# A change to a kernel

A Trainium2 kernel in raw Bass. Each change is traced through the code before it is run; then its result is given, and at the end why.

## The inputs

From the reference program:

~~~python
D_MODEL = 1024
BATCH = 1
SEQ = 1024
DEPTH = 1
DEC_BATCH = 8
DEC_SEQ = 8
PAST_LEN = 4096
PAGE_SIZE = 128
N_HEADS = 8
HEAD_DIM = 64
N_KV_HEADS = 2
GROUP = N_HEADS // N_KV_HEADS
ATTN_DIM = N_HEADS * HEAD_DIM
KV_DIM = N_KV_HEADS * HEAD_DIM
N_IDX_HEADS = 4
IDX_DIM = 64
TOPK_MAX = 256
CONV_DIM = D_MODEL - ATTN_DIM
CONV_WIDTH = 3
MIX_DIM = ATTN_DIM + CONV_DIM
D_FF = 2816
PLE_DIM = 256
ROPE_THETA = 10000.0
RMS_EPS = 1e-6
Q_BLOCK = 128
_SPLITS = (ATTN_DIM, KV_DIM, KV_DIM, N_IDX_HEADS * IDX_DIM, IDX_DIM, N_IDX_HEADS, CONV_DIM, CONV_DIM, CONV_DIM)
PROJ_DIM = ATTN_DIM + 2 * KV_DIM + N_IDX_HEADS * IDX_DIM + IDX_DIM + N_IDX_HEADS + 3 * CONV_DIM
kernel_name = 'hybrid_dsa_shortconv_macaron_step'
_drawn_inputs = setup_inputs
def setup_inputs(seed: int = 0) -> dict:
    key = jax.random.key(seed)
    ks = jax.random.split(key, 32)
    f32 = jnp.float32
    n_pages = PAST_LEN // PAGE_SIZE
    n_pool = (DEC_BATCH * n_pages * 5) // 4
    def nrm(k, shape, scale):
        return jax.random.normal(k, shape, f32) * scale
    def gain(k, shape):
        return 1.0 + 0.05 * jax.random.normal(k, shape, f32)
    page_table = jax.random.permutation(ks[0], n_pool)[:DEC_BATCH * n_pages].reshape(DEC_BATCH, n_pages).astype(jnp.int32)
    return {
        'x_prompt': nrm(ks[1], (BATCH, SEQ, D_MODEL), 1.0),
        'x_sample': nrm(ks[2], (DEC_BATCH, DEC_SEQ, D_MODEL), 1.0),
        'cache_k': nrm(ks[3], (DEPTH, n_pool, PAGE_SIZE, N_KV_HEADS, HEAD_DIM), 1.0),
        'cache_v': nrm(ks[4], (DEPTH, n_pool, PAGE_SIZE, N_KV_HEADS, HEAD_DIM), 1.0),
        'cache_idx_k': nrm(ks[5], (DEPTH, n_pool, PAGE_SIZE, IDX_DIM), 1.0),
        'state_conv': nrm(ks[6], (DEPTH, DEC_BATCH, CONV_WIDTH - 1, CONV_DIM), 1.0),
        'page_table': page_table,
        'p_prompt': nrm(ks[7], (DEPTH, BATCH, SEQ, PLE_DIM), 1.0),
        'p_sample': nrm(ks[8], (DEPTH, DEC_BATCH, DEC_SEQ, PLE_DIM), 1.0),
        'g_ffn1': gain(ks[9], (DEPTH, D_MODEL)),
        'w1_gate': nrm(ks[10], (DEPTH, D_MODEL, D_FF), D_MODEL ** -0.5),
        'w1_up': nrm(ks[11], (DEPTH, D_MODEL, D_FF), D_MODEL ** -0.5),
        'w1_down': nrm(ks[12], (DEPTH, D_FF, D_MODEL), D_FF ** -0.5),
        'g_mix': gain(ks[13], (DEPTH, D_MODEL)),
        'w_in': nrm(ks[14], (DEPTH, D_MODEL, PROJ_DIM), D_MODEL ** -0.5),
        'conv_w': nrm(ks[15], (DEPTH, CONV_WIDTH, CONV_DIM), CONV_WIDTH ** -0.5),
        'w_out': nrm(ks[16], (DEPTH, MIX_DIM, D_MODEL), MIX_DIM ** -0.5),
        'g_ffn2': gain(ks[17], (DEPTH, D_MODEL)),
        'w2_gate': nrm(ks[18], (DEPTH, D_MODEL, D_FF), D_MODEL ** -0.5),
        'w2_up': nrm(ks[19], (DEPTH, D_MODEL, D_FF), D_MODEL ** -0.5),
        'w2_down': nrm(ks[20], (DEPTH, D_FF, D_MODEL), D_FF ** -0.5),
        'g_ple': gain(ks[21], (DEPTH, D_MODEL)),
        'w_ple_gate': nrm(ks[22], (DEPTH, D_MODEL, D_MODEL), D_MODEL ** -0.5),
        'w_ple_proj': nrm(ks[23], (DEPTH, PLE_DIM, D_MODEL), PLE_DIM ** -0.5),
        'g_final': gain(ks[24], (D_MODEL,)),
    }
def setup_inputs(seed=0):
    import zlib
    import numpy as np
    out = dict(_drawn_inputs(seed))
    spreads = {}
    factors = {'g_ffn2': 3.735, 'g_ple': 7.362}
    for name, (base, spread) in spreads.items():
        noise = np.random.default_rng([zlib.crc32(name.encode()), seed]).standard_normal(out[name].shape)
        drawn = base * np.exp(spread * noise) if base else spread * noise
        out[name] = __import__('jax').numpy.asarray(drawn.astype(out[name].dtype))
    for name, factor in factors.items():
        out[name] = (out[name] * factor).astype(out[name].dtype)
    return out
~~~

## The kernel

This version passes the check below. Parts that the changes do not touch are left out, as marked.

~~~python
import numpy as np
import concourse.bass as bass
from concourse import mybir
from contextlib import ExitStack
f32, f32r, bf16, i32 = mybir.dt.float32, mybir.dt.float32r, mybir.dt.bfloat16, mybir.dt.int32
ALU, ACT, AX = mybir.AluOpType, mybir.ActivationFunctionType, mybir.AxisListType
D, FF = 1024, 2816
SEQ, NB, DT = 1024, 8, 8
T = SEQ + NB * DT
KT, FT = D // 128, FF // 128
PAIRS = FT // 2
PAST, PAGE = 4096, 128
PAGES = PAST // PAGE
NPOOL = NB * PAGES * 5 // 4
TOPK = 256
HALF = PAST // 2
HW = HALF + DT
# ... lines 18 to 25 left out
POOL_LO = [kt for kt in range(KT) if kt not in DVE_LO.values()]
# ... lines 27 to 43 left out
        yield "head", c, 0
        if c:
            yield "sums", c - 1, 0
        yield "rest", c, 0
        if c:
            yield "spread", c - 1, 0
            for kt in range(KT):
                yield "scale", c - 1, kt
    yield "sums", 2, 0
    yield "spread", 2, 0
    for kt in range(KT):
        yield "scale", 2, kt
def first_norm():
    for c in range(3):
        for m in range(KT):
            yield "down", c, m
        yield "sums", c, 0
        yield "spread", c, 0
        for kt in range(KT):
            yield "scale", c, kt
def program(nc, x_in, consts_in, ident_in, sel_in, wg_in, ptab_in, rope_in, w_gu, w_d, w_ring, w_pp,
            idx_pages, kv_pages, p_in, y_out, k_out, v_out, ik_out, conv_out, x_spill, idx_flat):
    ctx = ExitStack()
    with ctx:
        def at(name, shape, dt, offset):
            return nc.alloc_sbuf_tensor_at(name, shape, dt, offset=16512 + offset)
        def sem(name):
            return ctx.enter_context(nc.semaphore(name))
        ones = at("ones", [128, 128], f32, 0)
        consts = at("consts", [128, 64], f32, 512)
        eps = at("eps", [128, 1], f32, 768)
        zero = at("zero", [128, 1], f32, 800)
        ident = at("ident", [128, 2, 128], f32, 832)
        tri = ident[:, 1, :]
        sel = at("sel", [128, NB, 64], bf16, 1856)
        conv_st = at("conv_st", [128, 4, NB, 2], f32, 2880)
        iw = at("iw", [128, 9, 4], f32, 3136)
        conv_new = at("conv_new", [128, 4, 18], f32, 3296)
        ptab = at("ptab", [1, NB * PAGES], i32, 3584)
        mx = at("mx", [128, 2], f32, 4640)
        nb = at("nb", [128, 2], f32, 4672)
        rs = at("rs", [128, 2], f32, 4704)
        ri = at("ri", [128, 2], f32, 4736)
        mx9 = at("mx9", [64, 2, 9], f32, 4768)
        cnt = at("cnt", [128, 8], f32, 4896)
        cstmp = at("cstmp", [128, 2, NB, 2], f32, 4928)
        wgt = at("wgt", [128, 2, 128], f32, 5056)
        x = at("x", [128, KT, T], f32, 6144)
        convf = at("convf", [128, 4, T], f32, 6144)
        tb = [at(f"tb{i}", [128, T], f32, 23552 + 4352 * i) for i in range(4)]
        attn = at("attn", [128, 4, T], f32, 23552)
        xn_hi = at("xn_hi", [128, KT, T], f32r, 40960)
        xn_lo = at("xn_lo", [128, KT, T], f32r, 75776)
        h_hi = at("h_hi", [128, 2, T], f32r, 135168)
        h_lo = at("h_lo", [128, 2, T], f32r, 143872)
        gu_hi = [at(f"gu_hi{s}", [128, 2, KT, 128], f32r, o) for s, o in enumerate((168960, 110592))]
        gu_lo = [at(f"gu_lo{s}", [128, 2, KT, 128], f32r, o) for s, o in enumerate((177152, 118784))]
        raw_gu = at("raw_gu", [128, 2, KT, 128], f32, 126976)
        d_hi = at("d_hi", [128, 2, D], f32r, 152576)
        d_lo = at("d_lo", [128, 2, D], f32r, 160768)
        raw_d = at("raw_d", [128, D], f32, 185344)
        silu = at("silu", [128, 3, 364], f32, 189440)
        hf = at("hf", [128, 3, 364], f32, 193824)
        sq_low = [at(f"sq_low{kt}", [128, T], f32, 135168 + 4352 * kt if kt < 7 else 198208) for kt in range(KT)]
        sq_high = [at(f"sq_high{kt}", [128, T], f32, 168960 + 4352 * kt) for kt in range(KT)]
        sq_last = [at(f"sq_last{kt}", [128, T], f32, 152576 + 4352 * kt) for kt in range(KT)]
        sq = [sq_low, sq_high, sq_low, sq_high, sq_last]
        diag = at("diag", [128, 3, 128], f32, 206848)
        ssq = at("ssq", [128, T], f32, 208384)
        rstd = at("rstd", [128, 2, 2, 3], f32, 6080)
        wi_hi = [at(f"wi_hi{s}", [128, KT, 128], f32r, 110592 + 4096 * s) for s in range(2)]
        wi_lo = [at(f"wi_lo{s}", [128, KT, 128], f32r, 118784 + 4096 * s) for s in range(2)]
        wraw = [at(f"wraw{s}", [128, KT, 128], f32, 126976 + 4096 * s) for s in range(2)]
        rope = at("rope", [128, 2, T], f32, 135168)
        qT = at("qT", [128, 4, T], f32, 143872)
        kT = at("kT", [128, T], f32, 161280)
        iqT = at("iqT", [128, 2, T], f32, 165632)
        ikT = at("ikT", [128, T], f32, 174336)
        iwT = at("iwT", [128, T], f32, 187136)
        V = at("V", [128, 8, 128], f32, 178688)
# ... lines 124 to 131 stand in the diff
        room = at("room", [128, 6], f32, 4672)
        keep = at("keep", [128, 6], i32, 4704)
        thr = at("thr", [128, 6], i32, 4736)
        cand = at("cand", [128, 6], i32, 4768)
        bit_i = at("bit_i", [128, 6], i32, 4896)
        ties = at("ties", [128, 1024], mybir.dt.float16, 207616)
        iqbd = at("iqbd", [128, 4, 64], f32, 209664)
        ikn = at("ikn", [128, 4, DT], f32, 210688)
        Wm = at("Wm", [128, 2, 64], f32, 210816)
        WT = at("WT", [128, 2, 128], f32, 211328)
        kn = at("kn", [128, NB * DT], f32, 212352)
        idxp = [at(f"idxp{s}", [128, 4, 512], f32, 40960 + 8192 * s) for s in range(2)]
# ... lines 144 to 149 stand in the diff
        s_reached, s_other, s_bit_f, s_keep, s_thr, s_cand, s_bit_i = small
        smask = at("smask", [128, HW], bf16, 96384)
        qbd = at("qbd", [128, NB, 64], f32, 100512)
        vn = at("vn", [DT, NB, 128], f32, 102560)
        dg = at("dg", [128, 2, 128], f32, 5056)
        kT_hi = at("kT_hi", [128, SEQ], f32r, 165632)
        kT_lo = at("kT_lo", [128, SEQ], f32r, 169728)
        qb_hi = [at(f"qb_hi{s}", [128, 4, 128], f32r, 53760 + 2048 * s) for s in range(2)]
        qb_lo = [at(f"qb_lo{s}", [128, 4, 128], f32r, 57856 + 2048 * s) for s in range(2)]
        inv = at("inv", [128, 128], f32, 53248)
        inv_s = at("inv_s", [128, 64], f32, 209664)
        Sx = [at("Sx0", [128, 1024], f32, 205568), at("Sx1", [128, 1024], f32, 40960)]
        PT = [at("PT0", [128, 8, 128], f32, 45056), at("PT1", [128, 8, 128], f32, 49152)]
        Sa = [at(f"Sa{s}", [64, NS], f32, 40960 + 16416 * s) for s in range(2)]
        K_hi = at("K_hi", [128, PAGES, 128], f32r, 73792)
        PTa = [at(f"PTa{s}", [128, 8, 64], f32, 90688 + 2048 * s) for s in range(2)]
        kvr = [at(f"kvr{s}", [128, PAGES, 256], f32r, 110592 + 32768 * s) for s in range(3)]
        qs_hi = at("qs_hi", [128, NB, 64], f32r, 209920)
        qs_lo = at("qs_lo", [128, NB, 64], f32r, 100512)
        kn_hi = at("kn_hi", [128, NB * DT], f32r, 211968)
        kn_lo = at("kn_lo", [128, NB * DT], f32r, 212352)
        kv = [at(f"kv{s}", [128, PAGES, 256], f32, 110592 + 32768 * s) for s in range(3)]
        pe_raw = at("pe_raw", [128, 2, T], f32, 152576)
        pe_hi = at("pe_hi", [128, 2, T], f32r, 135168)
        pe_lo = at("pe_lo", [128, 2, T], f32r, 143872)
        pp_raw = [at(f"pp_raw{s}", [128, 2, 128], f32, 198208 + 1024 * s) for s in range(2)]
        pp_hi = [at(f"pp_hi{s}", [128, 2, 128], f32r, 200256 + 1024 * s) for s in range(2)]
        pp_lo = [at(f"pp_lo{s}", [128, 2, 128], f32r, 202304 + 1024 * s) for s in range(2)]
        y = at("y", [128, KT, T], f32, 40960)
        ps = ctx.enter_context(nc.psum_tensor("ps", [128, 8, 512], f32))
        gain = lambda k, kt: consts[:, k * KT + kt:k * KT + kt + 1]
        tap = lambda j, w: consts[:, 40 + 3 * j + w:41 + 3 * j + w]
        causal8 = consts[64:128, 52:60]
        def block_cols(b):
            o = 128 * (b * (b + 1) // 2)
            return scores[:, o:o + 128 * (b + 1)]
        def halves(u):
            return 1 if u // 8 < 4 else 2
        def logits(u):
            k = halves(u)
            return ps[:, 2 * (u % 2):2 * (u % 2) + k, 0:128 * (u // 8 + 1) // k]
        def bit_unit(j):
            return 1 + 7 * j // 4
        x_loaded = [sem(f"x_loaded{c}") for c in range(3)]
        consts_loaded, sel_loaded, sel_ready, memset_done = sem("consts_loaded"), sem("sel_loaded"), sem("sel_ready"), sem("memset_done")
        sq_done, ssq_done, sums_done, rms_done, recip_done = sem("sq_done"), sem("ssq_done"), sem("sums_done"), sem("rms_done"), sem("recip_done")
        diag_done, spread_done, xnf_done, xn_hi_done = sem("diag_done"), sem("spread_done"), sem("xnf_done"), sem("xn_hi_done")
        xn_pool, xn_dve = sem("xn_pool"), sem("xn_dve")
        F = []
        for f in range(2):
            F.append({n: sem(f"ffn{f}_{n}") for n in (
                "gu_loaded", "d_loaded", "gu_hi_done", "gu_ready", "d_hi_done", "d_ready", "gate_done", "up_done",
                "silu_done", "hmul_done", "h_hi_done", "h_ready", "down_done", "acc_done")})
        idx_gathered, x_spilled, rope_loaded = sem("idx_gathered"), sem("x_spilled"), sem("rope_loaded")
        wi_loaded = [sem(f"wi_loaded{s}") for s in range(2)]
        wi_hi_done, wi_ready, z_done, z_free = sem("wi_hi_done"), sem("wi_ready"), sem("z_done"), sem("z_free")
        iw_out, iw_done, iw_copied = sem("iw_out"), sem("iw_done"), sem("iw_copied")
        rope_step, rope_dve = sem("rope_step"), sem("rope_dve")
        rope_pstep, rope_pool, conv_step, conv_summed, conv_done = sem("rope_pstep"), sem("rope_pool"), sem("conv_step"), sem("conv_summed"), sem("conv_done")
        idx_mm, idx_relu, idx_acc = sem("idx_mm"), sem("idx_relu"), sem("idx_acc")
        prep_zero, prep_dve, wt_done, wm_t, wm_ready = sem("prep_zero"), sem("prep_dve"), sem("wt_done"), sem("wm_t"), sem("wm_ready")
        kn_ready, qbd_zero, qbd_ready, s0_pad = sem("kn_ready"), sem("qbd_zero"), sem("qbd_ready"), sem("s0_pad")
        v_t, v_copied = sem("v_t"), sem("v_copied")
        idx_loaded = [sem(f"idx_loaded{s}") for s in range(2)]
        si_mm, si_relu, si_w, si_evac = sem("si_mm"), sem("si_relu"), sem("si_w"), sem("si_evac")
        top_step, hits_done = sem("top_step"), sem("hits_done")
        qk_done, inv_done, smax_done, nb_done, exp_done, ri_done, dg_done = sem("qk_done"), sem("inv_done"), sem("smax_done"), sem("nb_done"), sem("exp_done"), sem("ri_done"), sem("dg_done")
        tr_done, pt_done, pv_done, o_done = sem("tr_done"), sem("pt_done"), sem("pv_done"), sem("o_done")
        att_hi_done, k_split, q_split, qs_split, K_split = sem("att_hi_done"), sem("k_split"), sem("q_split"), sem("qs_split"), sem("K_split")
        bit_step, bit_ready, thr_step, cand_done, half_counted, s_counted = sem("bit_step"), sem("bit_ready"), sem("thr_step"), sem("cand_done"), sem("half_counted"), sem("s_counted")
        stop_step, smask_ready = sem("stop_step"), sem("smask_ready")
        kv_loaded = [sem(f"kv_loaded{s}") for s in range(3)]
        s_mm, s_evac, s_mx, s_nb, s_exp, s_ri, s_norm = sem("s_mm"), sem("s_evac"), sem("s_mx"), sem("s_nb"), sem("s_exp"), sem("s_ri"), sem("s_norm")
        s_tr, s_pt, s_pvg, s_pv, s_inv, s_o = sem("s_tr"), sem("s_pt"), sem("s_pvg"), sem("s_pv"), sem("s_inv"), sem("s_o")
        x_back, mix_hi, mixa_ready, mixc_ready, wo_added = [sem(f"x_back{j}") for j in range(4)], sem("mix_hi"), sem("mixa_ready"), sem("mixc_ready"), sem("wo_added")
        pe_loaded, pe_hi_done, pe_ready = sem("pe_loaded"), sem("pe_hi_done"), sem("pe_ready")
        pp_loaded = [sem(f"pp_loaded{s}") for s in range(2)]
        pp_hi_done, pp_ready = sem("pp_hi_done"), sem("pp_ready")
        pg_done, pj_done, sig_done, pmul_done, ple_done = sem("pg_done"), sem("pj_done"), sem("sig_done"), sem("pmul_done"), sem("ple_done")
        stored = sem("stored")
# ... lines 230 to 244 left out
        def add_square(eng, k, c, m):
# ... lines 246 to 251 left out
            eng.tensor_tensor(ssq[:, o:o + n], (sq[k][0] if m == 1 else ssq)[:, o:o + n], sq[k][m][:, o:o + n], ALU.add).then_inc(ssq_done, 1)
# ... lines 253 to 257 left out
        def _(sp):
# ... lines 259 to 270 left out
            def ffn_loads(f, i, beside):
                with sp.Fori(0, 2) as s:
# ... lines 273 to 276 left out
                with sp.Fori(0, 2) as s:
# ... lines 278 to 282 left out
            with sp.Fori(0, NB) as i:
                ffn_loads(0, i, True)
            with sp.Fori(NB, PAIRS) as i:
# ... lines 286 to 313 left out
            def kv_load(b):
                with sp.Fori(0, PAGES // 16) as j:
# ... lines 316 to 339 left out
            with sp.Fori(0, PAIRS) as i:
# ... lines 341 to 358 left out
        def _(pool):
# ... lines 360 to 370 left out
            def ffn(f):
                s_ = F[f]
                pool.drain().then_inc(s_["gu_ready"], 1)
                pool.drain().then_inc(s_["d_ready"], 1)
                def split_gu(i, s):
                    pool.wait_ge(s_["gu_loaded"], i * 32 + 16 * (s + 1))
                    pool.wait_ge(s_["up_done"], i * 6 + (3 * s + 1))
                    nc.gpsimd.tensor_tensor(gu_hi[s][:, :, :, :], raw_gu[:, :, :, :], zero[:, :].unsqueeze(2).unsqueeze(3).to_broadcast([128, 2, KT, 128]), ALU.add).then_inc(s_["gu_hi_done"], 1)
                    pool.wait_ge(s_["gu_hi_done"], i * 2 + (s + 1))
                    nc.gpsimd.tensor_tensor(gu_lo[s][:, :, :, :], raw_gu[:, :, :, :], gu_hi[s][:, :, :, :].bitcast(f32), ALU.subtract).then_inc(s_["gu_ready"], 1)
                def split_d(i):
                    pool.wait_ge(s_["down_done"], i * 24 + W_READY)
                    for s in range(2):
                        pool.wait_ge(s_["d_loaded"], i * 32 + 16 * (s + 1))
                        nc.gpsimd.tensor_tensor(d_hi[:, s, :], raw_d[:, :], zero[:, :].to_broadcast([128, D]), ALU.add).then_inc(s_["d_hi_done"], 1)
# ... lines 386 to 394 left out
                with pool.Fori(1, PAIRS) as i:
# ... lines 396 to 413 left out
            for t in range(T_K, N_IN):
                if t + 2 < N_IN:
                    ring_lo(t + 2)
                if t in range(T_K, T_V):
# ... lines 418 to 422 left out
                    g.tensor_tensor(z[:, :], z[:, :], rope[:, 0, :], ALU.mult)
                    step(g.tensor_tensor(zs[:, :], zs[:, :], rope[:, 1, :], ALU.mult), rope_pstep, rsteps)
                    g.tensor_tensor(dst, z[:, :], zs[:, :], ALU.add).then_inc(rope_pool, 1)
# ... lines 426 to 428 left out
                if t >= T_CONV and (t - T_CONV) % 3 == 1:
# ... lines 430 to 434 left out
                    st(g.tensor_tensor(u[:, :], u[:, :], a[:, :], ALU.mult))
                    g.tensor_copy(conv_new[:, j, 0:2], u[:, SEQ - 2:SEQ])
                    g.tensor_copy(conv_new[:, j, 2:18].rearrange("p (b t) -> p b t", t=2), us(u)[:, :, DT - 2:DT])
                    for lag in (1, 2):
                        g.tensor_scalar(cstmp[:, lag - 1, :, :], conv_st[:, j, :, :], tap(j, 2 - lag), None, ALU.mult)
                    g.tensor_scalar(yb[:, :], u[:, :], tap(j, 2), None, ALU.mult)
                    for lag in (1, 2):
                        st(g.tensor_scalar(a[:, :], u[:, :], tap(j, 2 - lag), None, ALU.mult))
                        g.tensor_tensor(yb[:, lag:SEQ], yb[:, lag:SEQ], a[:, 0:SEQ - lag], ALU.add)
                        g.tensor_tensor(us(yb)[:, :, lag:DT], us(yb)[:, :, lag:DT], us(a)[:, :, 0:DT - lag], ALU.add)
                        st(g.tensor_tensor(us(yb)[:, :, 0:lag], us(yb)[:, :, 0:lag], cstmp[:, lag - 1, :, 2 - lag:2], ALU.add))
                    pool.drain().then_inc(conv_summed, 1)
                if t >= T_CONV and (t - T_CONV) % 3 == 2:
                    pool.wait_ge(z_free, 3 * t + 3)
                    g.tensor_tensor(convf[:, j, :], yb[:, :], cb[:, :], ALU.mult).then_inc(conv_done, 1)
            pool.wait_ge(z_done, 3 * N_IN)
            g.memset(S0[0:64, HALF:HW], NEG).then_inc(s0_pad, 1)
# ... lines 452 to 460 left out
            def split(hi, lo, raw, zeros, done):
                g.tensor_tensor(hi, raw, zeros, ALU.add).then_inc(att_hi_done, 1)
# ... lines 463 to 468 left out
            def sample_bit(j):
                pool.wait_ge(s_counted, j + 1)
                sb(g.tensor_tensor(s_other[:, :], s_reached[:, :], s_other[:, :], ALU.add))
                if j == 0:
                    sb(g.tensor_scalar(s_thr[:, :], s_other[:, :], TOPK - 0.5, -1.0, ALU.is_lt, ALU.mult))
                else:
                    sb(g.tensor_scalar(s_keep[:, :], s_other[:, :], TOPK - 0.5, s_bit_f[:, :], ALU.is_ge, ALU.mult))
                sb(g.tensor_scalar(s_bit_f[:, :], s_bit_f[:, :], 0.5, None, ALU.mult))
# ... lines 477 to 481 left out
            g.memset(s_cand[:, :].bitcast(f32), 0.0).then_inc(bit_ready, 1)
# ... lines 483 to 519 left out
        def _(act):
# ... lines 521 to 539 left out
            def ffn(f):
                s_ = F[f]
                normed(act, 2 * f, 2)
                with act.Fori(0, PAIRS) as i:
# ... lines 544 to 629 left out
            for kc in range(9):
# ... lines 631 to 638 left out
                A(S0[64 * half:64 * half + 64, o:o + n], ps[64 * half:64 * half + 64, 4 + kc % 2, 0:n], ACT.Copy).then_inc(si_evac, 1)
# ... lines 640 to 650 left out
            for u in range(65):
                if u < 64:
                    n = 128 * (u // 8 + 1)
                    act.wait_ge(nb_done, u + 1)
                    A(Sx[u % 2][:, 0:n], Sx[u % 2][:, 0:n], ACT.Exp, bias=nb[:, u % 2:u % 2 + 1], scale=0.125,
                      accum_out=rs[:, u % 2:u % 2 + 1]).then_inc(exp_done, 1)
                if u >= 1:
                    G = pt_evac(u - 1, G)
            for b in range(NB):
                act.wait_ge(s_nb, b + 1)
                A(Sa[b % 2][:, :], Sa[b % 2][:, :], ACT.Exp, bias=nb[0:64, b % 2:b % 2 + 1], scale=0.125,
                  accum_out=rs[0:64, b % 2:b % 2 + 1]).then_inc(s_exp, 1)
# ... lines 663 to 720 left out
        def _(dve):
            v = nc.vector
            dve.wait_ge(consts_loaded, 16 * 5)
            def norm(k, order, add):
                for what, c, m in order:
                    o, n = CH[c]
                    if what in ("down", "rest"):
                        if k:
                            add(c, m)
# ... lines 730 to 737 left out
                    elif what == "sums":
# ... lines 739 to 741 left out
                        for j in range(3):
                            last = v.tensor_scalar(diag[:, j, :], ident[:, 0, :], rstd[:, c % 2, 1, j:j + 1], None, ALU.mult)
                        last.then_inc(diag_done, 1)
                    elif what == "scale":
                        dve.wait_ge(spread_done, 3 * k + c + 1)
                        out = sq[k][m][:, o:o + n] if k < 4 else y[:, m, o:o + n]
                        v.scalar_tensor_tensor(out=out, in0=x[:, m, o:o + n], scalar=gain(k, m),
                                               in1=ps[:, 3 + c, 0:n], op0=ALU.mult, op1=ALU.mult).then_inc(xnf_done, 1)
# ... lines 750 to 753 left out
            def ffn(f):
                s_ = F[f]
                dve.drain().then_inc(s_["acc_done"], 2)
                def product(i, s, c):
# ... lines 758 to 761 left out
                    v.tensor_tensor(ps[:, 3 + c, 0:n], silu[:, c, 0:n], ps[:, 3 + c, 0:n], ALU.mult).then_inc(s_["hmul_done"], 1)
# ... lines 763 to 769 left out
                def add(i, c, m):
                    o, n = CH[c]
                    dve.wait_ge(s_["down_done"], i * 24 + (W_READY + 8 * c + m + 1))
                    v.scalar_tensor_tensor(out=x[:, m, o:o + n], in0=ps[:, 6 + m % 2, 0:n], scalar=0.5,
                                           in1=x[:, m, o:o + n], op0=ALU.mult, op1=ALU.add).then_inc(s_["acc_done"], 1)
                def add_beside(i, c, j, s, h):
                    product(j, s, h)
                    for m in range(KT):
                        add(i, c, m)
                    low(j, s, h)
                for c in range(3):
                    h_part(0, 0, c)
                with dve.Fori(0, PAIRS - 1) as i:
                    h_part(i, 1, 0)
                    add_beside(i, 0, i, 1, 1)
                    add_beside(i, 1, i, 1, 2)
                    add_beside(i, 2, i + 1, 0, 0)
                    h_part(i + 1, 0, 1)
                    h_part(i + 1, 0, 2)
                for c in range(3):
                    h_part(PAIRS - 1, 1, c)
                norm(2 * f + 1, ffn_tail(), lambda c, m: add(PAIRS - 1, c, m))
            count = {}
            def step(ins, s):
                count[id(s)] = count.get(id(s), 0) + 1
                ins.then_inc(s, 1)
                dve.wait_ge(s, count[id(s)])
            dve.drain().then_inc(F[0]["hmul_done"], 3)
            dve.drain().then_inc(F[0]["h_ready"], 3)
            norm(0, first_norm(), None)
            dve.wait_ge(sel_ready, 1)
            ffn(0)
            normed(dve, 1, 2)
            dve.wait_ge(rope_loaded, 16)
            for t in range(3):
                z, zs = (tb[0], tb[1]) if t % 2 == 0 else (tb[2], tb[3])
                dst = iqT[:, t, :] if t < 2 else ikT[:, :]
                dve.wait_ge(z_free, 3 * t + 3)
                v.tensor_tensor(z[:, :], z[:, :], rope[:, 0, :], ALU.mult)
                step(v.tensor_tensor(zs[:, :], zs[:, :], rope[:, 1, :], ALU.mult), rope_step)
                v.tensor_tensor(dst, z[:, :], zs[:, :], ALU.add).then_inc(rope_dve, 1)
            dve.wait_ge(iw_done, 1)
            v.tensor_copy(iw[:, :, :], ps[:, 6, 0:288].rearrange("p (a b) -> p a b", b=32)[:, :, 0:4]).then_inc(iw_copied, 1)
            dve.wait_ge(prep_zero, 1)
            dve.wait_ge(rope_dve, 3)
            for h in range(4):
                for b2 in range(2):
                    src = iqT[64 * (h % 2):64 * (h % 2) + 64, h // 2, SEQ:T].rearrange("p (pr b t) -> p pr b t", b=2, t=DT)
                    v.tensor_copy(iqbd[64 * b2:64 * b2 + 64, :, 32 * b2 + 8 * h:32 * b2 + 8 * h + 8], src[:, :, b2, :])
            for b2 in range(2):
                src = ikT[64 * b2:64 * b2 + 64, SEQ:T].rearrange("p (pr b t) -> p pr b t", b=2, t=DT)
                last = v.tensor_copy(ikn[64 * b2:64 * b2 + 64, :, :], src[:, :, b2, :])
            last.then_inc(prep_dve, 1)
            dve.wait_ge(iw_copied, 1)
            for gr in range(2):
                for h in range(4):
                    pick = lambda a: a[:, gr, :].rearrange("p (b h t) -> p b h t", h=4, t=DT)[:, :, h, :]
                    last = v.tensor_scalar(pick(WT), pick(wgt), iw[:, 8, h:h + 1], None, ALU.mult)
            last.then_inc(wt_done, 1)
            q = 0
            for b in range(2, 8):
                sc = block_cols(b)
                for h in range(4):
                    for o in range(0, 128 * (b + 1), 512):
                        n = min(512, 128 * (b + 1) - o)
                        dve.wait_ge(idx_relu, q + 1)
                        wait(dve, idx_acc, q)
                        if h == 0:
                            v.tensor_scalar(sc[:, o:o + n], rl[:, q % 2, 0:n], iw[:, b, 0:1], None, ALU.mult).then_inc(idx_acc, 1)
                        else:
                            v.scalar_tensor_tensor(out=sc[:, o:o + n], in0=rl[:, q % 2, 0:n], scalar=iw[:, b, h:h + 1],
                                                   in1=sc[:, o:o + n], op0=ALU.mult, op1=ALU.add).then_inc(idx_acc, 1)
                        q += 1
                dve.wait_ge(idx_acc, q)
                last = v.tensor_tensor(sc[:, 128 * b:], sc[:, 128 * b:], tri, ALU.add)
            last.then_inc(top_step, 1)
            count[id(top_step)] = 1
            dve.wait_ge(wm_t, 1)
            for gr in range(2):
                last = v.tensor_copy(Wm[:, gr, :], ps[:, 6, 128 * gr + 64:128 * gr + 128])
            last.then_inc(wm_ready, 1)
            dve.wait_ge(top_step, 1)
            m0, m1 = block_cols(0), block_cols(1)
# ... lines 853 to 867 stand in the diff
            dve.drain()
            v.tensor_copy(bit_i[:, :], bit_f[:, :])
# ... lines 870 to 889 stand in the diff
            dve.drain()
            for b in range(2, 8):
                sc, n, t = block_cols(b), 128 * (b + 1), t_f[:, b - 2:b - 1]
                v.tensor_scalar(equal[:, 0:n], sc, t, None, ALU.is_equal)
                dve.drain()
                v.tensor_tensor_scan(ties[:, 0:n], equal[:, 0:n], equal[:, 0:n], 0.0, ALU.add, ALU.max)
                dve.drain()
                v.scalar_tensor_tensor(out=ties[:, 0:n], in0=ties[:, 0:n], scalar=room[:, b - 2:b - 1], in1=equal[:, 0:n], op0=ALU.is_gt, op1=ALU.mult)
                dve.drain()
                v.scalar_tensor_tensor(out=sc, in0=sc, scalar=t, in1=ties[:, 0:n], op0=ALU.is_lt, op1=ALU.add)
                dve.drain()
                v.tensor_scalar(sc, sc, OFF, None, ALU.mult)
            dve.drain()
            dve.wait_ge(si_evac, 9)
            dve.wait_ge(s0_pad, 1)
            step(v.tensor_tensor(S0[64:128, HALF:HW], S0[64:128, HALF:HW], causal8, ALU.add), stop_step)
            def o_evac(k):
                dve.wait_ge(pv_done, 2 * k + 2)
                b, g_ = divmod(k, 4)
                wait(dve, o_done, k)
                v.tensor_copy(inv[:, :], ps[:, 6 + k % 2, 128:256]).then_inc(inv_done, 1)
                dve.wait_ge(inv_done, k + 1)
                v.tensor_tensor(attn[:, g_, 128 * b:128 * b + 128], ps[:, 6 + k % 2, 0:128], inv[:, :], ALU.mult).then_inc(o_done, 1)
            groups = [0]
            for u in range(64):
                groups.append(groups[-1] + (u // 8 + 1 + 3) // 4)
            dve.wait_ge(conv_done, 4)
            st = lambda ins: step(ins, stop_step)
            def sample_count(j):
                dve.wait_ge(bit_ready, j + 1)
                if j >= 2:
                    v.tensor_tensor(s_thr[:, :], s_thr[:, :], s_keep[:, :], ALU.bitwise_xor).then_inc(thr_step, 1)
                    dve.wait_ge(thr_step, j - 1)
# ... lines 923 to 929 stand in the diff
            tau = s_thr[:, :].bitcast(f32)
            def sample_ties():
                dve.wait_ge(bit_ready, 33)
                st(v.tensor_tensor(s_thr[:, :], s_thr[:, :], s_keep[:, :], ALU.bitwise_xor))
                st(v.tensor_scalar(Wk[:, :], S0[:, :], tau, None, ALU.is_gt, ALU.add, accum_out=cnt[:, 0:1]))
                st(v.tensor_scalar(eqb[:, :], S0[:, :], tau, None, ALU.is_equal, ALU.add, accum_out=cnt[:, 1:2]))
            def sample_room():
                v.tensor_copy(cnt[0:64, 2:3], cnt[64:128, 0:1])
                v.tensor_copy(cnt[64:128, 2:3], cnt[0:64, 0:1])
                v.memset(cnt[0:64, 3:4], 0.0)
                st(v.tensor_copy(cnt[64:128, 3:4], cnt[0:64, 1:2]))
                st(v.tensor_tensor(cnt[:, 4:5], cnt[:, 0:1], cnt[:, 2:3], ALU.add))
                st(v.tensor_tensor(cnt[:, 4:5], cnt[:, 4:5], cnt[:, 3:4], ALU.add))
                st(v.tensor_scalar(cnt[:, 5:6], cnt[:, 4:5], -1.0, float(TOPK), ALU.mult, ALU.add))
                st(v.tensor_tensor_scan(cum[:, :], eqb[:, :], eqb[:, :], 0.0, ALU.add, ALU.max))
            def sample_mask():
                st(v.scalar_tensor_tensor(out=cum[:, :], in0=cum[:, :], scalar=cnt[:, 5:6], in1=eqb[:, :], op0=ALU.is_le, op1=ALU.mult))
                st(v.tensor_tensor(Wk[:, :], Wk[:, :], cum[:, :], ALU.add))
                v.tensor_scalar(smask[:, :], Wk[:, :], -1.0, -OFF, ALU.add, ALU.mult).then_inc(smask_ready, 1)
            def inverse(u):
                dve.wait_ge(exp_done, u + 1)
                v.reciprocal(ri[:, u % 2:u % 2 + 1], rs[:, u % 2:u % 2 + 1]).then_inc(ri_done, 1)
                dve.wait_ge(ri_done, u + 1)
                wait(dve, pv_done, u - 1)
                v.tensor_scalar(dg[:, u % 2, :], ident[:, 0, :], ri[:, u % 2:u % 2 + 1], None, ALU.mult).then_inc(dg_done, 1)
            beside = {bit_unit(j): (lambda j=j: sample_count(j)) for j in range(32)}
            beside.update({57: sample_ties, 59: sample_room, 61: sample_mask})
            for u in range(64):
                n = 128 * (u // 8 + 1)
                s = u % 2
                dve.wait_ge(qk_done, u + 1)
                if u >= 2:
                    dve.wait_ge(tr_done, groups[u - 1])
                v.tensor_tensor_reduce(out=Sx[s][:, 0:n].rearrange("p (a b) -> p a b", a=halves(u)), in0=logits(u),
                                       in1=block_cols(u // 8).rearrange("p (a b) -> p a b", a=halves(u)),
                                       scale=1.0, scalar=NEG, op0=ALU.add, op1=ALU.max, accum_out=mx[:, s:s + 1]).then_inc(smax_done, 1)
                dve.wait_ge(smax_done, u + 1)
                v.tensor_scalar(nb[:, s:s + 1], mx[:, s:s + 1], -0.125, None, ALU.mult).then_inc(nb_done, 1)
                if u >= 1:
                    inverse(u - 1)
                if u >= 3 and u % 2 == 1:
                    o_evac((u - 3) // 2)
                if u in beside:
                    beside[u]()
            inverse(63)
            o_evac(31)
            def s_out(b):
                dve.wait_ge(s_pv, b + 1)
                wait(dve, s_o, b)
                v.tensor_copy(inv_s[:, :], ps[:, 6 + b % 2, 64:128]).then_inc(s_inv, 1)
                dve.wait_ge(s_inv, b + 1)
                for n in range(2):
                    last = v.tensor_tensor(attn[64 * n:64 * n + 64, :, SEQ + 8 * b:SEQ + 8 * b + 8],
                                           ps[64 * n:64 * n + 64, 6 + b % 2, 32 * n:32 * n + 32].rearrange("p (g t) -> p g t", t=DT),
                                           inv_s[64 * n:64 * n + 64, 32 * n:32 * n + 32].rearrange("p (g t) -> p g t", t=DT), ALU.mult)
                last.then_inc(s_o, 1)
            def s_inverse(b):
                s = b % 2
                dve.wait_ge(s_exp, b + 1)
                v.reciprocal(ri[0:64, s:s + 1], rs[0:64, s:s + 1]).then_inc(s_ri, 1)
                dve.wait_ge(s_ri, b + 1)
                v.tensor_scalar(dg[0:64, s, 0:64], ident[0:64, 0, 0:64], ri[0:64, s:s + 1], None, ALU.mult).then_inc(s_norm, 1)
            dve.wait_ge(smask_ready, 1)
            for b in range(NB):
                s = b % 2
                for kc in range(9):
                    q = 9 * b + kc
                    n = 512 if kc < 8 else DT
                    dve.wait_ge(s_mm, q + 1)
                    if kc == 5 and b >= 1:
                        s_inverse(b - 1)
                    if kc == 0 and b >= 2:
                        dve.wait_ge(s_tr, 5 * (b - 1))
                    v.tensor_scalar(Sa[s][:, 512 * kc:512 * kc + n], ps[0:64, q % 4, 0:n], 1.0, None, ALU.mult, ALU.max,
                                    accum_out=mx9[:, s, kc:kc + 1]).then_inc(s_evac, 1)
                dve.wait_ge(s_evac, 9 * (b + 1))
                v.tensor_reduce(mx[0:64, s:s + 1], mx9[:, s, :], axis=AX.X, op=ALU.max).then_inc(s_mx, 1)
                dve.wait_ge(s_mx, b + 1)
                v.tensor_scalar(nb[0:64, s:s + 1], mx[0:64, s:s + 1], -0.125, None, ALU.mult).then_inc(s_nb, 1)
                if b >= 1:
# ... lines 1010 to 1015 left out
            def residual(m, c):
# ... lines 1017 to 1020 left out
                v.tensor_tensor(x[:, m, o:o + n], ps[:, (3 * w + c) % 6, 0:n], x[:, m, o:o + n], ALU.add).then_inc(wo_added, 1)
# ... lines 1022 to 1028 left out
            dve.drain().then_inc(F[1]["hmul_done"], 3)
            dve.drain().then_inc(F[1]["h_ready"], 3)
            norm(2, tile_tail(), lambda c, m: residual(N_OUT - 1, c))
            ffn(1)
            def embed(m, c):
# ... lines 1034 to 1037 left out
                v.tensor_tensor(hf[:, c, 0:n], silu[:, c, 0:n], ps[:, 3 + c, 0:n], ALU.mult).then_inc(pmul_done, 1)
                dve.wait_ge(pmul_done, q + 1)
                v.tensor_tensor(x[:, m, o:o + n], x[:, m, o:o + n], hf[:, c, 0:n], ALU.add).then_inc(ple_done, 1)
# ... lines 1041 to 1049 left out
        def _(pe):
# ... lines 1051 to 1072 left out
            def ffn(f, between):
# ... lines 1074 to 1128 left out
                with pe.Fori(1, PAIRS - 1) as i:
# ... lines 1130 to 1147 left out
            def ffn_free(f):
                pe.drain().then_inc(F[f]["down_done"], W_READY)
                pe.drain().then_inc(F[f]["up_done"], 4)
# ... lines 1151 to 1182 left out
            with pe.Fori(0, (N_IN - 3) // 2) as i:
# ... lines 1184 to 1450 left out
~~~

## The check

Each version is built for the chip and then run in the instruction-level simulator with its race detector on. The run must end, and the outputs must be finite and agree with the reference within bounds. A version can fail by a data race, a semaphore race, a deadlock, NaN or inf, wrong values, a read of memory that it has not written, or a refusal by the build. The simulator fills memory that was never written with NaN and refuses most reads of bytes that still belong to an earlier tile. The race detector takes semaphore waits and drains, with what follows from them, as order. Queue order serves between TensorE's matmuls and transposes, except in the row-tile case below; on another engine it does not order a compute instruction's write after an earlier compute instruction's read, whatever the distance. It also counts as data races, when nothing orders them, two engines on one PSUM bank and 32-partition quadrant, reads included; two matmuls from different row tiles of one tiling mode into one bank and quadrant; and two Pool instructions in which different Q7 cores both read or both write the same 16 partitions, the cores being counted from each operand's start partition. A wait on an engine's compute instruction covers its earlier compute instructions. Most reads of SBUF or PSUM bytes last written under another tensor's name are refused, padding included.

## Change 1, to the kernel above

~~~diff
--- before.py
+++ after.py
@@ -124,8 +124,9 @@
         vT = at("vT", [128, T], f32, 182784)
         scores = at("scores", [128, 4608], f32, 187136)
         rl = at("rl", [128, 2, 512], f32, 205568)
-        hit = [at(f"hit{b}", [128, 128 * (b + 1)], bf16, o)
+        top = [at(f"top{b}", [128, 128 * (b + 1)], bf16, o)
                for b, o in ((2, 5056), (3, 205568), (4, 206592), (5, 207872), (6, 178688), (7, 180480))]
+        sink = [at(f"sink{b}", [128, 128 * (b + 1)], bf16, 77888 + 128 * (b + 3) * (b - 2)) for b in range(2, 8)]
         equal = at("equal", [128, 1024], bf16, 205568)
         reached = at("reached", [128, 6], f32, 4608)
         bit_f = at("bit_f", [128, 6], f32, 4640)
@@ -144,6 +145,7 @@
         R = [at(f"R{s}", [128, 2, 512], f32, 57344 + 4096 * s) for s in range(2)]
         S0 = at("S0", [128, HW], f32, 65536)
         Wk = at("Wk", [128, HW], f32, 73760)
+        S_top = at("S_top", [128, HW], bf16, 73760)
         eqb = at("eqb", [128, HW], bf16, 81984)
         cum = at("cum", [128, HW], f32, 86112)
         small = [at(f"small{j}", [128, 1], f32 if j < 3 else i32, 94336 + 32 * j) for j in range(7)]
@@ -853,15 +855,19 @@
             v.tensor_scalar(m0, tri, OFF, None, ALU.max)
             v.memset(m1[:, 0:128], 0.0)
             v.tensor_scalar(m1[:, 128:256], tri, OFF, None, ALU.max)
-            def reach(cand_f, op, out):
+            def upper(a):
+                return a.bitcast(bf16).rearrange("p (n two) -> p n two", two=2)[:, :, 1]
+            def reach(values, cand_f, op, out):
                 for b in range(2, 8):
-                    last = v.tensor_scalar(hit[b - 2][:, :], block_cols(b), cand_f[:, b - 2:b - 1], None, op, ALU.add,
+                    last = v.tensor_scalar(sink[b - 2][:, :], values(b), cand_f[:, b - 2:b - 1], None, op, ALU.add,
                                            accum_out=out[:, b - 2:b - 1])
                 return last
             v.memset(bit_f[:, :], float(2 ** 31))
             v.memset(cand[:, :].bitcast(f32), 0.0)
             dve.drain()
-            reach(cand[:, :].bitcast(f32), ALU.is_ge, reached)
+            for b in range(2, 8):
+                v.tensor_copy(top[b - 2][:, :], upper(block_cols(b)))
+            reach(block_cols, cand[:, :].bitcast(f32), ALU.is_ge, reached)
             dve.drain()
             v.tensor_scalar(thr[:, :], reached[:, :], TOPK - 0.5, -1.0, ALU.is_lt, ALU.mult)
             v.tensor_scalar(bit_f[:, :], bit_f[:, :], 0.5, None, ALU.mult)
@@ -870,20 +876,21 @@
             dve.drain()
             v.tensor_tensor(cand[:, :], thr[:, :], bit_i[:, :], ALU.bitwise_xor)
             dve.drain()
-            with dve.Fori(0, 31) as i:
-                reach(cand[:, :].bitcast(f32), ALU.is_ge, reached)
-                dve.drain()
-                v.scalar_tensor_tensor(out=keep[:, :], in0=reached[:, :], scalar=TOPK - 0.5, in1=bit_f[:, :], op0=ALU.is_ge, op1=ALU.mult)
-                dve.drain()
-                v.tensor_scalar(bit_f[:, :], bit_f[:, :], 0.5, None, ALU.mult)
-                v.tensor_tensor(thr[:, :], thr[:, :], keep[:, :], ALU.bitwise_xor)
-                dve.drain()
-                v.tensor_copy(bit_i[:, :], bit_f[:, :])
-                dve.drain()
-                v.tensor_tensor(cand[:, :], thr[:, :], bit_i[:, :], ALU.bitwise_xor)
-                dve.drain()
+            for values, n in ((lambda b: top[b - 2][:, :], 15), (block_cols, 16)):
+                with dve.Fori(0, n) as i:
+                    reach(values, cand[:, :].bitcast(f32), ALU.is_ge, reached)
+                    dve.drain()
+                    v.scalar_tensor_tensor(out=keep[:, :], in0=reached[:, :], scalar=TOPK - 0.5, in1=bit_f[:, :], op0=ALU.is_ge, op1=ALU.mult)
+                    dve.drain()
+                    v.tensor_scalar(bit_f[:, :], bit_f[:, :], 0.5, None, ALU.mult)
+                    v.tensor_tensor(thr[:, :], thr[:, :], keep[:, :], ALU.bitwise_xor)
+                    dve.drain()
+                    v.tensor_copy(bit_i[:, :], bit_f[:, :])
+                    dve.drain()
+                    v.tensor_tensor(cand[:, :], thr[:, :], bit_i[:, :], ALU.bitwise_xor)
+                    dve.drain()
             t_f = thr[:, :].bitcast(f32)
-            last = reach(t_f, ALU.is_gt, reached)
+            last = reach(block_cols, t_f, ALU.is_gt, reached)
             last.then_inc(hits_done, 1)
             dve.drain()
             v.tensor_scalar(room[:, :], reached[:, :], -1.0, float(TOPK), ALU.mult, ALU.add)
@@ -923,7 +930,10 @@
                 if j >= 1:
                     v.tensor_tensor(s_cand[:, :], s_thr[:, :], s_bit_i[:, :], ALU.bitwise_xor).then_inc(cand_done, 1)
                     dve.wait_ge(cand_done, j)
-                v.tensor_scalar(eqb[:, :], S0[:, :], s_cand[:, :].bitcast(f32), None, ALU.is_ge, ALU.add, accum_out=s_reached[:, :]).then_inc(half_counted, 1)
+                v.tensor_scalar(eqb[:, :], S_top[:, :] if 1 <= j < 16 else S0[:, :], s_cand[:, :].bitcast(f32), None, ALU.is_ge, ALU.add,
+                                accum_out=s_reached[:, :]).then_inc(half_counted, 1)
+                if j == 0:
+                    v.tensor_copy(S_top[:, :], upper(S0[:, :]))
                 dve.wait_ge(half_counted, j + 1)
                 v.tensor_copy(s_other[0:64, :], s_reached[64:128, :])
                 v.tensor_copy(s_other[64:128, :], s_reached[0:64, :]).then_inc(s_counted, 1)
~~~

### Trace

1. The hunks in order.
   - `hit` is renamed `top`, with the same six addresses.
   - `sink` is new: six bf16 tiles from 77888.
   - `S_top`, bf16 [128, 2056], is new at 73760.
   - `reach` takes `values` and writes `sink`. `upper` views the high half of each fp32.
   - Six copies fill `top` before the sign pass.
   - The 31-trip loop becomes 15 trips on `top` and 16 on `block_cols`. The last `reach` uses `block_cols`.
   - `sample_count` reads `S_top` for 1 <= j < 16, and j = 0 fills it.

2. Sizes of `sink`, from `77888 + 128*(b+3)*(b-2)`.
   - b=2 starts at 77888 (768 B) and b=3 at 78656 (1024 B).
   - b=4 starts at 79680 (1280 B) and b=5 at 80960 (1536 B).
   - b=6 starts at 82496 (1792 B) and b=7 at 84288 (2048 B), ending at 86336.
   - The tiles abut without overlap. `S_top` ends at 73760 + 4112 = 77872, below 77888. No total grows.

3. Numbers, block search. Does the high half decide 15 bits exactly?
   - `bit_f` is 2^31 and is halved before the first candidate, so trips 0 to 14 test 2^30 down to 2^16. The second loop tests 2^15 down to 2^0. 15 + 16 = 31.
   - With `thr` = 0 the candidate's low 16 bits are zero. For a positive score, dropping low bits leaves `>=` unchanged.
   - With `thr` = -1 the first candidate is 0xBFFFFFFF, and its low bits stay all ones through bit 16. A negative score passes when its magnitude is at most that, and clearing the score's low bits cannot change this.
   - A tiny negative becomes -0, which still fails every positive candidate and passes every negative one. Sign pass, final pass and tie pass read full fp32. The result is exact.

4. Operands of `upper`. Bitcasting n fp32 gives 2n bf16, and `[:, :, 1]` takes the upper half in little-endian order with step 2. Start addresses are multiples of 2, which is the SBUF alignment rule. A bf16 to bf16 copy keeps the value. The accumulator outputs remain the fp32 `reached` and `s_reached`, and bf16 discard outputs were already used there.

5. Order inside the block search.
   - The copies into `top` are followed by `reach(block_cols, ...)`, which touches only `scores`, `cand`, `sink` and `reached`, then by `dve.drain()`. The first read of `top` is four drains later.
   - Each trip ends `reach` with a drain, so `sink` and `reached` are rewritten after one. Both loops carry the same drains, including at the 15/16 border.

6. Who else uses the bytes of `top`?
   - 5056..5824 was `wgt`, read for `WT` before `last.then_inc(wt_done, 1)`. DVE's later waits on `idx_acc`, such as `dve.wait_ge(idx_acc, q)`, cover those reads.
   - 205568..209408 lies in `rl`. All 40 relus have arrived by the last `idx_relu` wait, and DVE's own reads are covered by `dve.wait_ge(top_step, 1)`.
   - 178688..182528 lies under `V`. The release is `last.then_inc(hits_done, 1)`, which comes after every read of `top`.
   - `equal` overwrites 205568 after drains, and is read under its own name.

7. Is `sink` free of others? The printed allocations over 77888..86336 are `xn_lo` (75776..110592), `Wk`, `eqb`, `cum` and `K_hi` (73792..90176).
   - `Wk`, `eqb` and `cum` are written by DVE in the attention loop, after the drains that close the block search. Each is written whole before it is read.
   - `K_hi` lies over the mask scratch `eqb`/`cum`, in use until `smask_ready`, well after `sink` dies.
   - S0 evacuation by ACT stays in 65536..73760, and the pages in `idxp` stay below 57344.

8. `xn_lo` is the real question: can PE still read it in projections when DVE first writes `sink`?
   - DVE has by then waited for `idx_relu` up to 40 and for `dve.wait_ge(wm_t, 1)`. Each stands behind a PE instruction, and a wait on PE covers its earlier ones; the Trainium skill's TensorE page states that matmuls start and complete in program order.
   - This closes if the index matmuls or the `Wm` transposes follow the projections on PE. Those PE lines (1151 to 1182 and 1184 to 1450) are left out.
   - `Wm` is fetched just before the search, for the sample index matmuls. Their results land in `S0`, inside `xn_hi`. That suggests that the projections come first.
   - Against it, the old `hit` tiles avoided the `xn_lo` range, and all later rope and conv work is on Pool. The order stays unproven by printed lines, and no printed line shows a violation.

9. `sample_count`, j = 0.
   - The count reads `S0`, then the copy writes `S_top`. `S0` is complete through `dve.wait_ge(si_evac, 9)`, `s0_pad` and the `stop_step` addition.
   - `half_counted` does not cover the copy. At j = 1, the `s_cand` operation increments `cand_done`, and `dve.wait_ge(cand_done, j)` covers everything earlier on DVE, the copy included. The read of `S_top` follows it.
   - S_top's bytes were `xn_hi` up to 75776 and `xn_lo` above. The `s0_pad` wait follows Pool's `pool.wait_ge(z_done, 3 * N_IN)`, so projections are over here.

10. Bits of the sample search. Candidate j tests 2^(31-j) if Pool starts `s_bit_f` at 2^31, in a left-out line. j = 1 gives 2^30, j = 15 gives 2^16, and j = 16 gives 2^15 on full `S0`. The boundary matches step 3.

11. End of `S_top`. The last read is at j = 15, in unit `bit_unit(15)` = 27. `Wk` is rewritten in `sample_ties` at unit 57, behind many DVE waits such as `half_counted`. `Sa1` and `K_hi` come later still. The reads of `S0` by `sample_ties` and j >= 16 find it untouched.

12. Semaphore counts. No increment is added or lost. `hits_done` still gets 1, `half_counted` one per j, and `s_counted` one per j. No new wait exists, so no new deadlock.

13. Weighing. Values, sizes, names and DVE order all close. The riskiest new access is the first `sink` write over `xn_lo`. The lines that bear on it are the `idx_relu` and `wm_t` waits, which hold it back if PE runs the projections first. A data race there would be the only fault foreseen. The forecast is a pass, with that reserve.

Verdict before the run: it passes the check (chance of passing: 62 in 100).

### Result

The version failed with a data race.

~~~text
RaceCondition: Single-core race (core 0)
READ(xn_lo_75) without proper synchronization with prior op WRITE(sink2_137) which is DVE instruction #601, but this READ is only synchronized with DVE instructions through #584.
Prior Instruction I-7276 : DVE TensorScalarPtr out=[dt.bfloat16@sink2_137_set:[[384, 128], [1, 384]], dt.float32@reached_144_set:[[6, 128], [1, 1]]] in=[dt.float32@scores_129_set+384:[[4608, 128], [1, 384]], dt.float32@cand_149_set:[[6, 128], [1, 1]]] op0=AluOpType.is_ge reverse0=False op1=AluOpType.add reverse1=False apply_transpose=False is_tensor_scalar_addr=False is_scalar_tensor_tensor=False is_tensor_tensor_scan=False negate_second_output=False 
Current Instruction I-11546 :  PE Matmult out=[dt.float32@ps_set+2048:[[4096, 128], [1, 362]]] in=[dt.float32r@xn_lo_75_set+364:[[8704, 128], [1, 362]], dt.float32r@wi_hi1_116_set:[[1024, 128], [1, 128]]] start_tensor_calc=False stop_tensor_calc=False tile_size=(128, 128) tile_position=(0, 0) 
~~~

## Trying a fix

Step 8 left open whether PE could still read `xn_lo`; the message says it can. DVE #601 is a sign-pass `reach` write to `sink2`, 384 wide, hence b=4. PE I-11546, a projection matmul, reads `xn_lo` but is ordered only after DVE #584. `sink` for b=4 spans 79680..80960, inside `xn_lo` at 75776..110592. The fault is the new allocation; `idx_relu` and `wm_t` do not end the projections. Moving `sink` needs 8448 bytes dead by then. `iqT`, 165632..174336, qualifies: its 40 index products have reached `idx_relu`, samples use `iqbd`. `ikT` is likely also the source of the `ik_out` store. `kT_hi` and `kT_lo` overlay `iqT`, so Pool must await `hits_done`. `S_top` follows `s0_pad`, after every projection, and needs no change.

~~~diff
--- before.py
+++ after.py
@@ -127,5 +127,5 @@
         top = [at(f"top{b}", [128, 128 * (b + 1)], bf16, o)
                for b, o in ((2, 5056), (3, 205568), (4, 206592), (5, 207872), (6, 178688), (7, 180480))]
-        sink = [at(f"sink{b}", [128, 128 * (b + 1)], bf16, 77888 + 128 * (b + 3) * (b - 2)) for b in range(2, 8)]
+        sink = [at(f"sink{b}", [128, 128 * (b + 1)], bf16, 165632 + 128 * (b + 3) * (b - 2)) for b in range(2, 8)]
         equal = at("equal", [128, 1024], bf16, 205568)
         reached = at("reached", [128, 6], f32, 4608)
@@ -452,4 +452,5 @@
             pool.wait_ge(z_done, 3 * N_IN)
             g.memset(S0[0:64, HALF:HW], NEG).then_inc(s0_pad, 1)
+            pool.wait_ge(hits_done, 1)
             g.memset(qbd[:, :, :], 0.0).then_inc(qbd_zero, 1)
             pool.wait_ge(qbd_zero, 1)
~~~

`sink` now ends at 174080, inside dead `iqT`, and leaves `xn_lo` alone. The Pool wait holds later splits into `kT_hi` and `kT_lo` behind the last `sink` write. It should not deadlock: the reported race shows that the search does not depend on the end of the projections, which Pool has already awaited there. The remaining risks are an unprinted user of `iqT`, a split placed elsewhere, or a second fault in the top-half search. A pass is likely. Chance of passing: 86 in 100.

The patched version passed the check.

The run confirms that moving `sink` off `xn_lo` ends the race; no chip ran it. It cures the fault and keeps both half-width searches. The cause misnames the write: "hence b=4" is false, since a width of 384 means b=2, 77888 to 78656. The Pool wait, untested alone, guesses at left-out splits and holds Pool's later work behind the search. A `dve.wait_ge(s0_pad, 1)` before the first `reach`, with `sink` left where it was, is another way by the printed lines; it was not run.

## Why change 1 failed

The rule, in the Trainium skill's architecture overview, is that engines run independently and that unsynchronised access to the same memory is a real hazard. Before the change, the discarded output went to `hit`, outside `xn_lo`, so the search needed no order against the remaining projections. A chip would be harmed: projections could multiply comparison results in place of the low part of the activations (not run).

The trace in hindsight. Step 8 asked the right question and stated a true condition: "This closes if the index matmuls or the `Wm` transposes follow the projections on PE." It then leaned the wrong way, that "the projections come first". PE's order helps only if the awaited instruction stands behind the last projection.

The printed code pointed the other way. DVE waits for `z_free` only to 9, for tiles 0 to 2. Tiles from `T_K` on, `T_V` apart, go to Pool, and `s0_pad`, the first DVE wait that the printed lines tie to `z_done` at `3 * N_IN`, stands after the search. Step 9 used that very wait to clear `S_top`, yet step 8 never noted that `sink` is written before it.

Step 8's argument from `S0` lying in `xn_hi` also proves nothing: those are ACT's writes, and DVE does not wait for `si_evac` until after the search. Step 13's pass therefore rested on an unproved order, although it named the right access and fault class. The address sums and bit arithmetic of steps 2 and 3 hold: the patched version keeps the tile sizes and the split into 15 and 16 trips, and it passed.

To carry over. When scratch is moved onto a buffer that another engine reads, find the wait on the writing engine that follows that buffer's last read, and check that it stands before the first write. A wait for a few early tiles of a projection does not release its shared input.
